# A change to a kernel

A Trainium2 kernel in raw Bass. Each change is traced through the code before it is run; then its result is given, and at the end why.

## The inputs

From the reference program:

~~~python
D_MODEL = 2048
BATCH = 1
SEQ = 512
DEPTH = 1
D_HEAD = 64
N_ATTN_HEADS = D_MODEL // 256
D_VALUE = 2 * D_HEAD
ATTN_WIDTH = N_ATTN_HEADS * D_VALUE
CONV_WIDTH = D_MODEL // 2
CONV_SIZE = 3
Q_BLOCK = 128
ROPE_THETA = 10000.0
NORM_EPS = 1e-5
DEEPNORM_ALPHA = (2.0 * DEPTH) ** 0.25
DEEPNORM_BETA = (8.0 * DEPTH) ** -0.25
SEG_WIDTHS = (ATTN_WIDTH, ATTN_WIDTH, ATTN_WIDTH, ATTN_WIDTH,
              CONV_WIDTH, CONV_WIDTH, CONV_WIDTH, CONV_WIDTH,
              D_MODEL, D_MODEL)
IN_WIDTH = sum(SEG_WIDTHS)
SEG_SPLITS = tuple(int(v) for v in np.cumsum(SEG_WIDTHS)[:-1])
kernel_name = "hybrid_diffattn_shortconv_gated_deepnorm"
_drawn_inputs = setup_inputs
def setup_inputs(seed: int = 0) -> dict:
    key = jax.random.key(seed)
    ks = jax.random.split(key, 20)
    f32 = jnp.float32
    L, D = DEPTH, D_MODEL
    nrm = lambda k, shape: jax.random.normal(k, shape, f32)
    x = nrm(ks[0], (BATCH, SEQ, D))
    c = nrm(ks[1], (BATCH, D))
    positions = jnp.broadcast_to(jnp.arange(SEQ, dtype=jnp.int32), (BATCH, SEQ))
    w_mod = nrm(ks[2], (L, D, 3 * D)) * (0.2 * D ** -0.5)
    b_mod = nrm(ks[3], (L, 3 * D)) * 0.02
    col_scale = jnp.concatenate([
        jnp.full((w,), DEEPNORM_BETA if i in (2, 6) else 1.0, f32)
        for i, w in enumerate(SEG_WIDTHS)])
    w_in = nrm(ks[4], (L, D, IN_WIDTH)) * (D ** -0.5) * col_scale
    lq1 = nrm(ks[5], (L, D_HEAD)) * 0.1
    lk1 = nrm(ks[6], (L, D_HEAD)) * 0.1
    lq2 = nrm(ks[7], (L, D_HEAD)) * 0.1
    lk2 = nrm(ks[8], (L, D_HEAD)) * 0.1
    subln_gain = 1.0 + 0.02 * nrm(ks[9], (L, D_VALUE))
    conv_w = nrm(ks[10], (L, CONV_SIZE, CONV_WIDTH)) * (CONV_SIZE ** -0.5)
    w_proj_a = nrm(ks[11], (L, ATTN_WIDTH, D)) * (DEEPNORM_BETA * ATTN_WIDTH ** -0.5)
    w_proj_b = nrm(ks[12], (L, CONV_WIDTH, D)) * (DEEPNORM_BETA * CONV_WIDTH ** -0.5)
    w_out = nrm(ks[13], (L, D, D)) * (DEEPNORM_BETA * D ** -0.5)
    ln_gain = 1.0 + 0.02 * nrm(ks[14], (L, D))
    ln_bias = 0.02 * nrm(ks[15], (L, D))
    return {"x": x, "c": c, "positions": positions, "w_mod": w_mod, "b_mod": b_mod,
            "w_in": w_in, "lambda_q1": lq1, "lambda_k1": lk1, "lambda_q2": lq2,
            "lambda_k2": lk2, "subln_gain": subln_gain, "conv_w": conv_w,
            "w_proj_a": w_proj_a, "w_proj_b": w_proj_b, "w_out": w_out,
            "ln_gain": ln_gain, "ln_bias": ln_bias}
def setup_inputs(seed=0):
    import zlib
    import numpy as np
    out = dict(_drawn_inputs(seed))
    spreads = {}
    factors = {'b_mod': 8.0,
     'lambda_q1': 200.0,
     'lambda_k1': 8.0,
     'lambda_q2': 8.0,
     'lambda_k2': 8.0,
     'subln_gain': 111.29,
     'conv_w': 4.026,
     'w_proj_a': 3.367,
     'w_proj_b': 4.109,
     'ln_gain': 21.425,
     'ln_bias': 21.331}
    for name, (base, spread) in spreads.items():
        noise = np.random.default_rng([zlib.crc32(name.encode()), seed]).standard_normal(out[name].shape)
        drawn = base * np.exp(spread * noise) if base else spread * noise
        out[name] = __import__('jax').numpy.asarray(drawn.astype(out[name].dtype))
    for name, factor in factors.items():
        out[name] = (out[name] * factor).astype(out[name].dtype)
    return out
~~~

## The kernel

This version passes the check below. Parts that the changes do not touch are left out, as marked.

~~~python
from contextlib import ExitStack
import itertools
import numpy as np
import concourse.bass as bass
from concourse import mybir
F32 = mybir.dt.float32
F32R = mybir.dt.float32r
I32 = mybir.dt.int32
ALU = mybir.AluOpType
ACT = mybir.ActivationFunctionType
AX = mybir.AxisListType
P = 128
D = 2048
T = 512
KT = D // P
HEADS = 8
DH = 64
SEG = 1024
NT = T // P
COLS = 512
GATE_A, GATE_B = 8 * SEG, 8 * SEG + D
EPS = 1e-5
ALPHA = 2.0 ** 0.25
LAMBDA_INIT = 0.8 - 0.6
BIG = 3.0e38
RAW_START = 4
BASE = 1
GROUPS = 8
G_COLS = 2 * P
MOD_CHUNKS = 4
MOD_STEPS = 4
SCALE_SLOTS = 8
# ... lines 33 to 46 stand in the diff
HEAD0 = HQ + 8
FIRST_BLOCKS = 4
G_TILES = 3
# ... lines 50 to 55 left out
FULL, SHORT = 2, 2
LATE_TILES = FULL * 4
S0, S_BLOCK0 = B0 + FULL * MERGE_HALVES, B_BLOCK0 + FULL * MERGE_BLOCKS
# ... lines 59 to 65 stand in the diff
TURNED_AT = {3: (0, 0), 2: (1, 0), 0: (1, 384), 1: (2, 0)}
PROB_AT = {3: 0, 2: 512, 0: 896, 1: 1024}
PACKED = 1280
# ... lines 69 to 78 left out
def decoder_block(nc, x, xT, cT, positions, w_mod, b_mod, b_cols, w_in, lams, gain, conv_w, w_tail,
                  ln_gain, ln_bias, consts, out):
    ctx = ExitStack()
    with ctx:
        def sb(name, shape, dt=F32, scope=None):
            return (scope or ctx).enter_context(nc.sbuf_tensor(name, shape, dt))
        def sem(name):
            return ctx.enter_context(nc.semaphore(name))
# ... lines 87 to 96 left out
        neg_lam = sb("neg_lam", [P, 1])
        row_max = sb("row_max", [P, 8])
        neg_max = sb("neg_max", [P, 8])
        row_sum = sb("row_sum", [P, 8])
# ... lines 101 to 120 stand in the diff
            place.close()
# ... lines 122 to 128 stand in the diff
                                        ("lam_in", [P, 4, DH], F32)])
        (bias_acc, bias_w, ya, gate_in, q_raw, q_rot, k_raw, k_rot, g_b, v_hi, z_a, e_a, prob0, prob1,
         prob_t, o_f, prod, mix) = stage([
            ("bias_acc", [P, SPILLED * P], F32), ("bias_w", [P, COLS], F32), ("ya", [P, HEADS, T], F32), ("gate_in", [P, D // 2], F32),
# ... lines 133 to 139 left out
        _, q_hi, q_lo, k_hi, k_lo, v_lo, _, pt_lo, pt_hi = stage([
# ... lines 141 to 145 left out
        _, sq_hi, sq_lo = stage([("before_sq", [P, (4 + HEADS) * T + D // 2 + 8 * T + 2 * PACKED], F32),
                                 ("sq_hi", [P, T], F32R), ("sq_lo", [P, T], F32R)])
        cb_f, cc_f = prob1[:, 0:T], prob1[:, T:2 * T]
# ... lines 149 to 157 stand in the diff
        g_raw = nc.dram_tensor("g_raw", (SPILLED * P, T), F32, kind="Internal").ap().rearrange(
            "(n p) t -> p n t", p=P)
        g_late = nc.dram_tensor("g_late", (HEADS * P, T), F32, kind="Internal").ap().rearrange(
            "(n p) t -> p n t", p=P)
        def scale_in(c):
            at = (c % SCALE_SLOTS) * MOD_STEPS * G_COLS
            return w_mod_in[:, at:at + MOD_STEPS * G_COLS].rearrange("p (k c) -> p k c", k=MOD_STEPS)
        def shift_in(d):
            at = (d % SHIFT_SLOTS) * MOD_STEPS * COLS
            return w_mod_in[:, at:at + MOD_STEPS * COLS].rearrange("p (k c) -> p k c", k=MOD_STEPS)
# ... lines 168 to 173 stand in the diff
        small_in = sem("small_in")
        ones_set = sem("ones_set")
# ... lines 176 to 207 left out
        raw_landed = [sem("raw_landed0"), sem("raw_landed1")]
        hi_ready = sem("hi_ready")
        lo_ready = sem("lo_ready")
        half_done = sem("half_done")
        bank_full = [sem(f"bank_full{n}") for n in range(3)]
        bank_drained = [sem(f"bank_drained{n}") for n in range(4)]
# ... lines 214 to 239 left out
        ya_done = sem("ya_done")
# ... lines 241 to 249 stand in the diff
        y_ready = sem("y_ready")
# ... lines 251 to 254 left out
        def _(pool):
            def store(n, first, tiles, source):
                pool.dma_start(g_raw[:, first:first + tiles, :], source).then_inc(g_stored[n], 16)
# ... lines 258 to 301 left out
            pool.wait_ge(late_stored, 16 * HEADS)
# ... lines 303 to 308 stand in the diff
                sp.wait_ge(lo_ready, i * (2 * per) + (2 * (u - 1) + RAW_START))
            def head_unit(s, col, raw_slot):
                rows = w_in[s * 4 * P:(s + 1) * 4 * P, :]
                for n, group in enumerate((0, SEG, GATE_B + LATE_TILES * P, 3 * SEG)):
                    sp.dma_start(raw[:, raw_slot, :, n * P:(n + 1) * P],
                                 rows[:, bass.ds(col + group, P)].rearrange("(k p) c -> p k c", p=P)
                                 ).then_inc(raw_landed[raw_slot], 16)
# ... lines 316 to 323 left out
            def first_tile(k):
                sp.dma_start(x_in[:, k, :], xT[k * P:(k + 1) * P, :]).then_inc(x_landed[0] if k else first_x, 16)
                row = w_in[k * P:(k + 1) * P, GATE_A:GATE_A + (4 + G_TILES) * P]
# ... lines 327 to 347 left out
            def plain_unit(w, r, col, i, per, unit):
                wait_raw(i, per, unit)
                sp.dma_start(raw[:, unit % 2], w[r * 4 * P:(r + 1) * 4 * P, bass.ds(col, COLS)].rearrange(
                    "(k p) c -> p k c", p=P)).then_inc(raw_landed[unit % 2], 64)
# ... lines 352 to 437 left out
            with sp.Fori(0, FULL) as i:
                for s in range(4):
                    plain_unit(w_in, s, i * COLS + GATE_B, i, 6, B0 // 2 + s)
                for s in (4, 5):
                    plain_unit(w_tail, s + 2, i * COLS, i, 6, B0 // 2 + s)
# ... lines 443 to 452 stand in the diff
            sp.wait_ge(stored, 16 * Y_COUNT[-1])
        @block.scalar
        def _(act):
            def copy(dst, src):
                return act.activation(dst, src, ACT.Copy)
# ... lines 458 to 463 left out
            def round_at(first, i, per, s):
                act.wait_ge(half_done, i * per + (first + s - LEAD + BASE))
                round_raw(first + s, i, per)
# ... lines 467 to 652 left out
            for s in range(MERGE_HALVES):
                round_at(A0, 0, 0, s + LEAD)
                if s == 7:
                    for n in range(4):
# ... lines 657 to 661 left out
                        act.activation(h[:, SPILLED + n, :], acc[:, n, :], ACT.Sigmoid
                                       ).then_inc(bank_drained[n], 1)
            for e in range(ENDS):
                for s in range(4):
                    round_at(A_END0, 0, 0, 4 * e + s + LEAD)
                    if s == 0:
                        act.wait_ge(bias_ready, 1)
                        act.wait_ge(g_back[e], 16)
# ... lines 670 to 678 stand in the diff
                    if s == 7:
                        act.wait_ge(y_split, 2 * HEADS)
                        for n in range(4):
                            act.wait_ge(h_ready, i * 4 + BASE)
                            if n < 3:
                                act.wait_ge(bank_full[n], i * 2 + (B_BLOCK0 + 1))
                            else:
                                act.wait_ge(half_done, i * MERGE_HALVES + (B0 + 8 + BASE))
                            act.activation(sig_b[:, n, :], acc[:, n, :], ACT.Sigmoid
# ... lines 688 to 725 stand in the diff
            def own(ins):
                ins.then_inc(step, 1)
                count[1] += 1
            def settle(i=0, per=0):
                dve.wait_ge(step, i * per + (count[0] + count[1]))
            def close(per, times=1):
                assert per == count[1], (per, count)
                count[0] += per * times
                count[1] = 0
            def lo_half(first, i, per, s):
                dve.wait_ge(hi_ready, i * per + (first + s + 1))
                f = first + s
                width = G_TILES * P if f < 2 * GROUPS and f % 2 else COLS
                ins = dve.tensor_tensor(w_lo[:, f % SLOTS, :, 0:width],
                                        raw[:, (f // 2) % 2, 2 * (f % 2):2 * (f % 2) + 2, 0:width],
                                        w_hi[:, f % SLOTS, :, 0:width].bitcast(F32), ALU.subtract)
                ins.then_inc(lo_ready, 1)
# ... lines 743 to 750 left out
            def sum_chunk(q, n, rows, width, sums):
                for a in range(MOD_STEPS):
                    e = MOD_STEPS * (MOD_CHUNKS * q + n) + a
                    dst = mod_sum[:, q % 2, a % sums, 0:width]
                    scale = c_col[:, MOD_STEPS * n + a:MOD_STEPS * n + a + 1]
# ... lines 756 to 1124 left out
            for n in range(4):
                dve.wait_ge(gate_reduced, 1)
                own(dve.tensor_scalar(gate[:, n * 512:(n + 1) * 512], misc[:, :] if n == 3 else sc[:, n, :],
                                      float(P), None, ALU.mult))
            dve.wait_ge(half_done, B0 + BASE)
# ... lines 1130 to 1139 stand in the diff
                for n in range(4):
                    if n < 3:
                        dve.wait_ge(bank_full[n], i * 2 + (B_BLOCK0 + 2))
                    else:
                        dve.wait_ge(half_done, i * MERGE_HALVES + (B0 + MERGE_HALVES + BASE))
                    dve.wait_ge(bank_drained[n], i * 2 + (B_BLOCK0 + 1 + BASE))
                    dve.tensor_tensor(sig_b[:, n, :], acc[:, n, :], sig_b[:, n, :], ALU.mult
                                      ).then_inc(bank_drained[n], 1)
                for n in range(4):
                    dve.wait_ge(bank_drained[n], i * 2 + (B_BLOCK0 + 2 + BASE))
                    tile = h[:, bass.ds(i * 4 + n, 1), :].rearrange("p a t -> p (a t)")
# ... lines 1151 to 1162 stand in the diff
                    else:
                        dve.wait_ge(half_done, S0 + 4 * (e + 1) + BASE)
                    dve.wait_ge(sig_ready, SPILLED + 4 * e + n + 1)
                    dve.tensor_tensor(sig_b[:, n, :], acc[:, n, :], sig_b[:, n, :], ALU.mult
                                      ).then_inc(bank_drained[n], 1)
                for n in range(4):
# ... lines 1169 to 1218 stand in the diff
                    dve.scalar_tensor_tensor(res[:, t, c0:c1], res[:, t, c0:c1], rstd[:, t:t + 1],
                                             ln_b[:, c0:c1], ALU.mult, ALU.add).then_inc(y_ready, 1)
        @block.tensor
        def _(pe):
            def three(dst, a_hi, a_lo, b_hi, b_lo, first, last):
                pe.matmul(dst, a_hi, b_hi, start=first, stop=False)
                pe.matmul(dst, a_hi, b_lo, start=False, stop=False)
                return pe.matmul(dst, a_lo, b_hi, start=False, stop=last)
            def half(first, i, per, s, block0, blocks, at, n_halves, m_hi, m_lo, tokens=False):
                pe.wait_ge(lo_ready, i * per + (first + s + 1 + RAW_START))
                slot = (first + s) % SLOTS
                for n in range(4):
                    if at == 0:
                        pe.wait_ge(bank_drained[n], i * blocks + block0 + BASE)
                    for kk in range(2):
                        k = 2 * at + kk
                        cols = slice(n * P, (n + 1) * P)
                        ends = at == 0 and kk == 0, at == n_halves - 1 and kk == 1
                        if tokens:
                            ins = three(acc[:, n, :], m_hi[:, k, cols], m_lo[:, k, cols],
                                        w_hi[:, slot, kk, :], w_lo[:, slot, kk, :], *ends)
                        else:
                            ins = three(acc[:, n, :], w_hi[:, slot, kk, cols], w_lo[:, slot, kk, cols],
                                        m_hi[:, k, :], m_lo[:, k, :], *ends)
                    if n == 3:
                        ins.then_inc(half_done, 1)
                    elif at == n_halves - 1:
                        ins.then_inc(bank_full[n], 1)
            def gate_half(g):
                f = 2 * g + 1
                pe.wait_ge(lo_ready, f + 1 + RAW_START)
                for n in range(G_TILES):
                    cols = slice(n * P, (n + 1) * P)
# ... lines 1252 to 1327 left out
            def attend(i, s):
# ... lines 1329 to 1352 left out
                if s == 6:
                    pe.wait_ge(v_split, i + 1)
                    pe.wait_ge(pt_ready, i + 1 + BASE)
                    for j in range(NT - 1):
                        at = slice(PROB_AT[3 - j], PROB_AT[3 - j] + T - j * P)
# ... lines 1358 to 1392 left out
            for n in range(4):
                dst = misc[:, :] if n == 3 else sc[:, n, :]
# ... lines 1395 to 1397 left out
            with pe.Fori(0, FULL) as i:
# ... lines 1399 to 1401 left out
                for s in range(8, 12):
                    half(B0, i, MERGE_HALVES, s, B_BLOCK0 + 1, 2, s - 8, 4, y_hi, y_lo)
# ... lines 1404 to 1432 stand in the diff
    from concourse.bass_utils import run_bass_kernel_spmd
# ... lines 1434 to 1452 left out
    ins, sent = {}, {}
# ... lines 1454 to 1456 left out
        ins[name] = nc.dram_tensor(f"in_{name}", v.shape, mybir.dt.from_np(v.dtype), kind="ExternalInput").ap()
# ... lines 1458 to 1461 left out
~~~

## The check

Each version is built for the chip and then run in the instruction-level simulator with its race detector on. The run must end, and the outputs must be finite and agree with the reference within bounds. A version can fail by a data race, a semaphore race, a deadlock, NaN or inf, wrong values, a read of memory that it has not written, or a refusal by the build. The simulator fills memory that was never written with NaN and refuses most reads of bytes that still belong to an earlier tile.

## Change 1, to the kernel above

~~~diff
--- before.py
+++ after.py
@@ -33,14 +33,12 @@
 SHIFT_SLOTS = 4
 SHIFTS = D // COLS
 SCALE_STEPS = GROUPS * MOD_CHUNKS * MOD_STEPS
-Y_PARTS = (((0, 1024), (1024, 2048)),) * (NT - 1) + (((0, 1024), (1024, 1664), (1664, 2048)),)
+Y_PARTS = (((0, 1024), (1024, 2048)), ((0, 1024), (1024, 1664), (1664, 2048)))
 Y_COUNT = tuple(itertools.accumulate(len(parts) for parts in Y_PARTS))
-SHARED = 2
 LEAD = 3
 SLOTS = 4
 HC_HALVES, HC_BLOCKS = 16, 2
 MERGE_HALVES, MERGE_BLOCKS = 12, 2
-OUT_HALVES, OUT_BLOCKS = 8, 1
 G2 = GROUPS * 2 + 2
 V0 = G2 + 8
 HQ = V0 + 16
@@ -59,7 +57,18 @@
 BIAS_PIECES = 6
 SHIFT_BEFORE = (G2 + 1, G2 + 4, G2 + 7, V0 + 3)
 O0, O_BLOCK0 = S0 + SHORT * 4, S_BLOCK0 + SHORT
-HALVES = O0 + (D // COLS) * OUT_HALVES
+A11_B11, S1_T1, S2_T2, S3_T3, A22_T4, A12_B21, S4_B22 = range(7)
+MID = D // 2
+HT = T // 2
+HK = KT // 2
+PIECES = {S1_T1: (0, 1), S2_T2: (1, 1), S3_T3: (0, 0), A22_T4: (1, 0), A12_B21: (1, 0), S4_B22: (1, 1)}
+LAST_ORDER = (4, 5, 6, 7, 0, 1, 2, 3)
+def step_of(m, i):
+    return O0 + HK * m + i
+def piece_of(m, i):
+    return HK * (m - 1) + i
+def t_count(m, i):
+    return HK * (m - 1) + i + 1
 PHASE_TILES = ((3, 2), (1, 0))
 SCORE_AT = {(0, 3): (0, 0), (0, 2): (1, 0), (1, 3): (2, 0), (1, 2): (3, 0),
             (0, 1): (0, 0), (0, 0): (0, 256), (1, 1): (1, 0), (1, 0): (1, 256)}
@@ -101,20 +110,25 @@
         stats = sb("stats", [P, NT, D // COLS, 6])
         mean_var = sb("mean_var", [P, NT, 2])
         rstd = sb("rstd", [P, NT])
-        sb("to_grid", [P, 4])
+        shifted = sb("shifted", [P, NT])
         raw = sb("raw", [P, 2, 4, COLS])
         w_hi = sb("w_hi", [P, SLOTS, 2, COLS], F32R)
         w_lo = sb("w_lo", [P, SLOTS, 2, COLS], F32R)
+        def stage(name_shapes):
+            scope = ExitStack()
+            made = [sb(n, s, d, scope) for n, s, d in name_shapes]
+            scope.close()
+            return made
+        a_hi, a_lo, chain = stage([("a_hi", [P, 2, HK, HT], F32R), ("a_lo", [P, 2, HK, HT], F32R),
+                                   ("chain", [P, HK, 2, COLS], F32)])
+        _, s3 = stage([("before_s3", [P, 3, HK, HT], F32), ("s3", [P, HK, HT], F32)])
+        _, ln_g, ln_b, x21, x11 = stage([("before_ln", [P, 4 * HK, HT], F32), ("ln_g", [P, D], F32),
+                                         ("ln_b", [P, D], F32), ("x21", [P, 2, MID], F32), ("x11", [P, 2, MID], F32)])
         act_hi = sb("act_hi", [P, KT, T], F32R)
         act_lo = sb("act_lo", [P, KT, T], F32R)
         gate = sb("gate", [P, D])
         cos = sb("cos", [P, T])
         sin = sb("sin", [P, T])
-        def stage(name_shapes):
-            scope = ExitStack()
-            made = [sb(n, s, d, scope) for n, s, d in name_shapes]
-            scope.close()
-            return made
         with ExitStack() as place:
             mod_sum = sb("mod_sum", [P, 2, 2, COLS], F32, place)
             g_out = sb("g_out", [P, 4, T], F32, place)
@@ -122,7 +136,7 @@
         with ExitStack() as place:
             sig_b = sb("sig_b", [P, 4, T], F32, place)
             place.close()
-        ln_g, ln_b = stage([("ln_g", [P, D], F32), ("ln_b", [P, D], F32)])
+        x_right, s_in = stage([("x_right", [P, 2, MID], F32), ("s_in", [P, HK, HT], F32)])
         yb = sb("yb", [P, HEADS, T])
         x_in, w_mod_in, lam_in = stage([("x_in", [P, KT, T], F32),
                                         ("w_mod_in", [P, SHIFT_SLOTS * MOD_STEPS * COLS], F32),
@@ -149,9 +163,9 @@
         z_b, e_b, o_sq, rms = q_raw, q_rot, k_raw, k_rot
         h, y_hi, y_lo = stage([("h", [P, KT, T], F32), ("y_hi", [P, HEADS, T], F32R),
                                ("y_lo", [P, HEADS, T], F32R)])
-        res, w_end_hi, w_end_lo, gated = stage([
-            ("res", [P, NT, D], F32), ("w_end_hi", [P, 2, 2, COLS], F32R), ("w_end_lo", [P, 2, 2, COLS], F32R),
-            ("gated", [P, NT, COLS], F32)])
+        _, res = stage([("before_res", [P, KT, T], F32), ("res", [P, NT, D], F32)])
+        w_end_hi, w_end_lo = stage([("w_end_hi", [P, HK // 2, 2, COLS], F32R), ("w_end_lo", [P, HK // 2, 2, COLS], F32R)])
+        gated = cos, sin
         acc = ctx.enter_context(nc.psum_tensor("acc", [P, 4, COLS], F32))
         sc = ctx.enter_context(nc.psum_tensor("sc", [P, 3, 512], F32))
         misc = ctx.enter_context(nc.psum_tensor("misc", [P, 512], F32))
@@ -168,6 +182,29 @@
         def scores(m, t, first, last):
             b, c0 = SCORE_AT[m, t]
             return misc[:, c0 + first:c0 + last] if b == 3 else sc[:, b, c0 + first:c0 + last]
+        def ring(r):
+            return raw[:, (r // 2) % 2, 2 * (r % 2):2 * (r % 2) + 2, :]
+        def bank(m, j):
+            if m % 2 == 0:
+                return acc[:, j, :]
+            return misc[:, :] if j == 3 else sc[:, j, :]
+        def quarter_of(name, tok, c):
+            r, q = {"C11": (0, 0), "C12": (0, 1), "C21": (1, 0), "C22": (1, 1)}[name]
+            return res[:, 2 * r + tok, q * MID + c * COLS:q * MID + (c + 1) * COLS]
+        def row_of(name, tok):
+            r, q = {"C11": (0, 0), "C12": (0, 1), "C21": (1, 0), "C22": (1, 1)}[name]
+            return res[:, 2 * r + tok, q * MID:(q + 1) * MID]
+        def activations(m, b):
+            ks, late = slice(4 * b, 4 * b + 4), slice(HK + 4 * b, HK + 4 * b + 4)
+            if m == A11_B11:
+                return h[:, ks, 0:HT]
+            if m == A22_T4:
+                return h[:, late, HT:T]
+            if m == A12_B21:
+                return h[:, late, 0:HT]
+            if m == S3_T3:
+                return s3[:, ks, :]
+            return s_in[:, ks, :]
         ident = cst[:, C_IDENT:C_IDENT + P]
         mask = cst[:, C_MASK:C_MASK + P]
         b_in = sem("b_in")
@@ -241,9 +278,26 @@
         yb_done = sem("yb_done")
         y_split = sem("y_split")
         h_ready = sem("h_ready")
-        h_hi_ready = sem("h_hi_ready")
-        h_split = sem("h_split")
-        late_in = sem("late_in")
+        chain_in = [sem(f"chain_in{n}") for n in range(4)]
+        piece_in = [sem(f"piece_in{n}") for n in range(SLOTS)]
+        t_made = sem("t_made")
+        s_made = sem("s_made")
+        a_hi_ready = sem("a_hi_ready")
+        a_lo_ready = sem("a_lo_ready")
+        m_full = sem("m_full")
+        m_copied = sem("m_copied")
+        m_added = sem("m_added")
+        c_made = sem("c_made")
+        c_gated = sem("c_gated")
+        x_parts = {name: sem(f"x_{name}_in") for name in ("C11", "C12", "C21", "C22")}
+        x_scaled = sem("x_scaled")
+        x_used = sem("x_used")
+        left_made = sem("left_made")
+        ln_in = sem("ln_in")
+        shift_made = sem("shift_made")
+        z_made = sem("z_made")
+        normed = sem("normed")
+        stored_late = sem("stored_late")
         step = sem("step")
         var_ready = sem("var_ready")
         std_ready = sem("std_ready")
@@ -303,6 +357,64 @@
             for e in range(SHORT):
                 pool.wait_ge(h_ready, LATE_TILES + 4 * e + BASE)
                 pool.dma_start(sig_b[:, :, :], g_late[:, 4 * e:4 * e + 4, :]).then_inc(late_back[e], 16)
+            def wait_piece(r):
+                pool.wait_ge(piece_in[r % SLOTS], 16 * (r // SLOTS + 1))
+            for i in range(HK):
+                wait_piece(piece_of(S1_T1, i))
+                pool.wait_ge(chain_in[i // 2], 16)
+                pool.wait_ge(lo_ready, step_of(A11_B11, i) + 1 + RAW_START)
+                pool.tensor_tensor(chain[:, i], ring(piece_of(S1_T1, i)), chain[:, i], ALU.subtract).then_inc(t_made, 1)
+            for i in range(HK):
+                wait_piece(piece_of(S2_T2, i))
+                pool.wait_ge(t_made, t_count(S1_T1, i))
+                pool.wait_ge(lo_ready, step_of(S1_T1, i) + 1 + RAW_START)
+                pool.tensor_tensor(chain[:, i], ring(piece_of(S2_T2, i)), chain[:, i], ALU.subtract).then_inc(t_made, 1)
+            for i in range(HK):
+                wait_piece(piece_of(S3_T3, i))
+                pool.wait_ge(t_made, t_count(S2_T2, i))
+                at = ring(piece_of(S3_T3, i))
+                pool.tensor_tensor(at, chain[:, i], at, ALU.subtract).then_inc(t_made, 1)
+            pool.wait_ge(m_added, 4)
+            pool.wait_ge(m_copied, 8)
+            for tok in range(2):
+                pool.tensor_tensor(row_of("C12", tok), row_of("C21", tok), row_of("C22", tok), ALU.add).then_inc(c_made, 1)
+            for i in range(HK):
+                wait_piece(piece_of(A22_T4, i))
+                pool.wait_ge(t_made, t_count(S3_T3, i))
+                pool.wait_ge(lo_ready, step_of(S2_T2, i) + 1 + RAW_START)
+                pool.tensor_tensor(chain[:, i], chain[:, i], ring(piece_of(A22_T4, i)), ALU.subtract).then_inc(t_made, 1)
+            pool.wait_ge(m_added, 8)
+            for tok in range(2):
+                pool.tensor_tensor(row_of("C22", tok), row_of("C22", tok), row_of("C21", tok), ALU.add).then_inc(c_made, 1)
+            def times_gate(name, q):
+                for tok in range(2):
+                    pool.tensor_tensor(row_of(name, tok), row_of(name, tok), gate[:, q * MID:(q + 1) * MID], ALU.mult
+                                       ).then_inc(c_gated, 1)
+            pool.wait_ge(c_made, 4)
+            times_gate("C22", 1)
+            times_gate("C12", 1)
+            pool.wait_ge(x_scaled, 1)
+            pool.wait_ge(c_gated, 4)
+            for tok in range(2):
+                pool.tensor_tensor(row_of("C12", tok), row_of("C12", tok), x_right[:, tok, :], ALU.add
+                                   ).then_inc(left_made, 1)
+            pool.wait_ge(m_added, 12)
+            times_gate("C21", 0)
+            pool.wait_ge(m_added, 16)
+            times_gate("C11", 0)
+            pool.wait_ge(ln_in, 32)
+            for n, t in enumerate((2, 3)):
+                pool.wait_ge(z_made, n + 1)
+                for c0 in (0, MID):
+                    pool.tensor_tensor(res[:, t, c0:c0 + MID], res[:, t, c0:c0 + MID], ln_g[:, c0:c0 + MID], ALU.mult
+                                       ).then_inc(normed, 1)
+                for e, c0 in enumerate((0, MID)):
+                    pool.wait_ge(normed, 4 * n + e + 1)
+                    pool.tensor_tensor(res[:, t, c0:c0 + MID], res[:, t, c0:c0 + MID], ln_b[:, c0:c0 + MID], ALU.add
+                                       ).then_inc(normed, 1)
+                pool.wait_ge(normed, 4 * n + 4)
+                pool.dma_start(out[t * P:(t + 1) * P, :], res[:, t, :]).then_inc(stored_late, 16)
+            pool.wait_ge(stored_late, 32)
         @block.sync
         def _(sp):
             def wait_raw(i, per, u):
@@ -443,10 +555,48 @@
             for e in range(SHORT):
                 for s in range(2):
                     plain_unit(w_tail, 6 + s, (FULL + e) * COLS, 0, 0, S0 // 2 + 2 * e + s)
-            with sp.Fori(0, D // COLS) as i:
-                for s in range(4):
-                    plain_unit(w_tail, s, i * COLS, i, 4, O0 // 2 + s)
-            for t in range(NT):
+            sp.wait_ge(half_done, S0 + BASE)
+            for n in range(4):
+                sp.dma_start(chain[:, 2 * n:2 * n + 2, :, :].rearrange("p k a c -> p k (a c)"),
+                             w_tail[2 * n * P:2 * (n + 1) * P, 0:MID].rearrange("(k p) c -> p k c", p=P)
+                             ).then_inc(chain_in[n], 16)
+            def piece(m, i):
+                r = piece_of(m, i)
+                if r < SLOTS:
+                    f = O0 - SLOTS + (r - O0) % SLOTS
+                    sp.wait_ge(lo_ready, f + 1 + RAW_START)
+                else:
+                    before, e = (r - SLOTS) // HK + 1, (r - SLOTS) % HK
+                    if before in (S3_T3, A12_B21, S4_B22):
+                        sp.wait_ge(lo_ready, step_of(before, e) + 1 + RAW_START)
+                    else:
+                        sp.wait_ge(t_made, t_count(before, e))
+                row, col = PIECES[m]
+                k = row * HK + (LAST_ORDER[i] if m == S4_B22 else i)
+                sp.dma_start(ring(r), w_tail[k * P:(k + 1) * P, col * MID:(col + 1) * MID].rearrange(
+                    "p (a c) -> p a c", a=2)).then_inc(piece_in[r % SLOTS], 16)
+            def x_part(dst, name, r, q):
+                sp.dma_start(dst, x[2 * r * P:2 * (r + 1) * P, q * MID:(q + 1) * MID].rearrange(
+                    "(t p) c -> p t c", p=P)).then_inc(x_parts[name], 16)
+            for m in range(S1_T1, S4_B22 + 1):
+                for i in range(HK):
+                    piece(m, i)
+                    if (m, i) == (S2_T2, 3):
+                        sp.wait_ge(h_ready, KT + BASE)
+                        x_part(x_right[:, :, :], "C22", 1, 1)
+                    if (m, i) == (A12_B21, 4):
+                        sp.wait_ge(lo_ready, step_of(A22_T4, HK - 1) + 1 + RAW_START)
+                        x_part(x21[:, :, :], "C21", 1, 0)
+                    if (m, i) == (A12_B21, 5):
+                        sp.wait_ge(x_used, 2)
+                        x_part(x_right[:, :, :], "C12", 0, 1)
+                    if (m, i) == (A12_B21, 6):
+                        sp.dma_start(ln_g[:, :], ln_gain.broadcast_to([P, D])).then_inc(ln_in, 16)
+                    if (m, i) == (A12_B21, 7):
+                        sp.dma_start(ln_b[:, :], ln_bias.broadcast_to([P, D])).then_inc(ln_in, 16)
+                    if (m, i) == (S4_B22, 3):
+                        x_part(x11[:, :, :], "C11", 0, 0)
+            for t in range(2):
                 for n, (c0, c1) in enumerate(Y_PARTS[t]):
                     sp.wait_ge(y_ready, Y_COUNT[t] - len(Y_PARTS[t]) + n + 1)
                     sp.dma_start(out[t * P:(t + 1) * P, c0:c1], res[:, t, c0:c1]).then_inc(stored, 16)
@@ -670,9 +820,47 @@
                         for n in range(4 * e, 4 * e + 4):
                             act.activation(h[:, n, :], h[:, n, :], ACT.Sigmoid, bias=mod[:, KT + n:KT + n + 1]
                                            ).then_inc(sig_ready, 1)
-            def h_hi(k):
-                act.wait_ge(h_ready, 4 * (k // 4 + 1) + BASE)
-                copy(act_hi[:, k, :], h[:, k, :]).then_inc(h_hi_ready, 1)
+            def out_hi(m, i):
+                f = step_of(m, i)
+                if m == A11_B11:
+                    act.wait_ge(chain_in[i // 2], 16)
+                    source = chain[:, i]
+                elif m in (S1_T1, S2_T2, A22_T4):
+                    act.wait_ge(t_made, t_count(m, i))
+                    source = chain[:, i]
+                else:
+                    r = piece_of(m, i)
+                    if m == S3_T3:
+                        act.wait_ge(t_made, t_count(m, i))
+                    else:
+                        act.wait_ge(piece_in[r % SLOTS], 16 * (r // SLOTS + 1))
+                    source = ring(r)
+                place = w_hi[:, f % SLOTS]
+                if m == S4_B22 and i < HK // 2:
+                    act.wait_ge(a_lo_ready, 2 * A12_B21 + 2)
+                    act.wait_ge(s_made, 6)
+                    place = w_end_hi[:, i]
+                elif m == S4_B22:
+                    act.wait_ge(half_done, f - 2 * SLOTS + 1 + BASE)
+                else:
+                    act.wait_ge(half_done, f - LEAD + BASE)
+                copy(place, source).then_inc(hi_ready, 1)
+            def hi_part(m, b):
+                if m == A11_B11:
+                    act.wait_ge(half_done, S0 + BASE)
+                    act.wait_ge(h_ready, 4 * (b + 1) + BASE)
+                if m >= 2:
+                    act.wait_ge(half_done, step_of(m - 1, 0) + BASE)
+                if m in (S1_T1, S2_T2, S4_B22, S3_T3):
+                    act.wait_ge(s_made, {S1_T1: 0, S2_T2: 2, S4_B22: 4, S3_T3: 6}[m] + b + 1)
+                copy(a_hi[:, m % 2, 4 * b:4 * b + 4, :], activations(m, b)).then_inc(a_hi_ready, 1)
+            def keep(m, name):
+                for j in range(4):
+                    if j < 3:
+                        act.wait_ge(m_full, 3 * m + j + 1)
+                    else:
+                        act.wait_ge(half_done, step_of(m + 1, 0) + BASE)
+                    copy(quarter_of(name, j // 2, j % 2), bank(m, j)).then_inc(m_copied, 1)
             with act.Fori(0, FULL) as i:
                 for s in range(MERGE_HALVES):
                     round_at(B0, i, MERGE_HALVES, s + LEAD)
@@ -688,38 +876,70 @@
                                            ).then_inc(bank_drained[n], 1)
             for e in range(SHORT):
                 for s in range(4):
-                    round_at(S0, 0, 0, 4 * e + s + LEAD)
+                    if 4 * e + s + LEAD < 4 * SHORT:
+                        round_at(S0, 0, 0, 4 * e + s + LEAD)
+                    else:
+                        out_hi(A11_B11, 4 * e + s + LEAD - 4 * SHORT)
                     if s == 0:
                         act.wait_ge(late_back[e], 16)
                         for n in range(4):
                             act.activation(sig_b[:, n, :], sig_b[:, n, :], ACT.Sigmoid).then_inc(sig_ready, 1)
-                    if e == 0:
-                        act.wait_ge(half_done, S0 + BASE)
-                        h_hi(2 * s)
-                        h_hi(2 * s + 1)
-                    else:
-                        h_hi(8 + s)
-            for k in range(KT - 4, KT):
-                h_hi(k)
-            act.wait_ge(half_done, O0 + BASE)
-            act.wait_ge(h_split, KT)
-            act.dma_start(res[:, :, :], x.rearrange("(t p) d -> p t d", p=P)).then_inc(late_in, 16)
-            act.dma_start(ln_g[:, :], ln_gain.broadcast_to([P, D])).then_inc(late_in, 16)
-            act.dma_start(ln_b[:, :], ln_bias.broadcast_to([P, D])).then_inc(late_in, 16)
-            with act.Fori(0, D // COLS - 1) as i:
-                for s in range(OUT_HALVES):
-                    round_at(O0, i, OUT_HALVES, s + LEAD)
-            last = D // COLS - 1
-            for s in range(LEAD, SHARED + SLOTS):
-                round_at(O0, last, OUT_HALVES, s)
-            for n in range(2):
-                f = O0 + last * OUT_HALVES + SHARED + SLOTS + n
-                act.wait_ge(raw_landed[(f // 2) % 2], 64 * (f // 4 + 1))
-                copy(w_end_hi[:, n], raw[:, (f // 2) % 2, 2 * n:2 * n + 2, :]).then_inc(hi_ready, 1)
-            for t in range(NT):
-                act.wait_ge(var_ready, t + 1)
+                    elif e == 0 and s < 3:
+                        hi_part(A11_B11, s - 1)
+            out_hi(A11_B11, 3)
+            hi_part(S1_T1, 0)
+            out_hi(A11_B11, 4)
+            hi_part(S1_T1, 1)
+            for i in range(5, HK):
+                out_hi(A11_B11, i)
+            for i in range(5):
+                out_hi(S1_T1, i)
+            keep(A11_B11, "C11")
+            hi_part(S2_T2, 0)
+            out_hi(S1_T1, 5)
+            hi_part(S2_T2, 1)
+            for i in (6, 7):
+                out_hi(S1_T1, i)
+            for i in range(5):
+                out_hi(S2_T2, i)
+            keep(S1_T1, "C22")
+            out_hi(S2_T2, 5)
+            hi_part(S3_T3, 0)
+            out_hi(S2_T2, 6)
+            hi_part(S3_T3, 1)
+            out_hi(S2_T2, 7)
+            for m in (S3_T3, A22_T4):
+                for i in range(5):
+                    out_hi(m, i)
+                hi_part(m + 1, 0)
+                out_hi(m, 5)
+                hi_part(m + 1, 1)
+                for i in (6, 7):
+                    out_hi(m, i)
+            for i in range(4):
+                out_hi(A12_B21, i)
+            act.wait_ge(x_parts["C12"], 16)
+            act.activation(x_right[:, :, :], x_right[:, :, :], ACT.Copy, scale=ALPHA).then_inc(x_scaled, 1)
+            out_hi(A12_B21, 4)
+            hi_part(S4_B22, 0)
+            out_hi(A12_B21, 5)
+            hi_part(S4_B22, 1)
+            for i in (6, 7):
+                out_hi(A12_B21, i)
+            for i in range(HK):
+                out_hi(S4_B22, i)
+            def root(n, t):
+                act.wait_ge(var_ready, n + 1)
                 act.activation(rstd[:, t:t + 1], mean_var[:, t, 1:2], ACT.Sqrt, bias=eps_col[:, 0:1]
                                ).then_inc(std_ready, 1)
+            for n, t in enumerate((2, 3)):
+                root(n, t)
+            for n, t in enumerate((2, 3)):
+                act.wait_ge(shift_made, n + 1)
+                act.activation(res[:, t, :], res[:, t, :], ACT.Identity, scale=rstd[:, t:t + 1],
+                               bias=shifted[:, t:t + 1]).then_inc(z_made, 1)
+            for t in range(2):
+                root(2 + t, t)
         @block.vector
         def _(dve):
             count = [0, 0]
@@ -1130,10 +1350,70 @@
             dve.wait_ge(yb_done, HEADS + BASE)
             split_y(yb)
             close(4 + HEADS)
-            def h_lo(k):
-                dve.wait_ge(h_hi_ready, k + 1)
-                dve.tensor_tensor(act_lo[:, k, :], h[:, k, :], act_hi[:, k, :].bitcast(F32), ALU.subtract
-                                  ).then_inc(h_split, 1)
+            def out_lo(m, i):
+                f = step_of(m, i)
+                dve.wait_ge(hi_ready, f + 1)
+                source = chain[:, i] if m in (A11_B11, S1_T1, S2_T2, A22_T4) else ring(piece_of(m, i))
+                end = m == S4_B22 and i < HK // 2
+                dve.tensor_tensor(w_end_lo[:, i] if end else w_lo[:, f % SLOTS], source,
+                                  (w_end_hi[:, i] if end else w_hi[:, f % SLOTS]).bitcast(F32), ALU.subtract
+                                  ).then_inc(lo_ready, 1)
+            def lo_part(m, b):
+                dve.wait_ge(a_hi_ready, 2 * m + b + 1)
+                ks = slice(4 * b, 4 * b + 4)
+                dve.tensor_tensor(a_lo[:, m % 2, ks, :], activations(m, b), a_hi[:, m % 2, ks, :].bitcast(F32),
+                                  ALU.subtract).then_inc(a_lo_ready, 1)
+            def sums_of_h(m, b):
+                ks, late = slice(4 * b, 4 * b + 4), slice(HK + 4 * b, HK + 4 * b + 4)
+                if m == S1_T1:
+                    dve.wait_ge(h_ready, HK + 4 * b + 4 + BASE)
+                    ins = dve.tensor_tensor(s_in[:, ks, :], h[:, ks, HT:T], h[:, late, HT:T], ALU.add)
+                if m == S2_T2:
+                    dve.wait_ge(a_lo_ready, 2 * S1_T1 + b + 1)
+                    ins = dve.tensor_tensor(s_in[:, ks, :], s_in[:, ks, :], h[:, ks, 0:HT], ALU.subtract)
+                if m == S4_B22:
+                    dve.wait_ge(a_lo_ready, 2 * S2_T2 + b + 1)
+                    ins = dve.tensor_tensor(s_in[:, ks, :], h[:, late, 0:HT], s_in[:, ks, :], ALU.subtract)
+                if m == S3_T3:
+                    dve.wait_ge(half_done, step_of(S2_T2, 0) + BASE)
+                    ins = dve.tensor_tensor(activations(m, b), h[:, ks, 0:HT], h[:, ks, HT:T], ALU.subtract)
+                ins.then_inc(s_made, 1)
+            def wait_full(m, j):
+                if j < 3:
+                    dve.wait_ge(m_full, 3 * m + j + 1)
+                else:
+                    dve.wait_ge(half_done, step_of(m + 1, 0) + BASE)
+            def add_product(m):
+                for j in range(4):
+                    c11, c21 = quarter_of("C11", j // 2, j % 2), quarter_of("C21", j // 2, j % 2)
+                    wait_full(m, j)
+                    if m == S2_T2:
+                        dve.wait_ge(m_copied, j + 1)
+                        ins = dve.tensor_tensor(c21, bank(m, j), c11, ALU.add)
+                    if m == S3_T3:
+                        dve.wait_ge(c_made, 2)
+                        dve.wait_ge(m_added, j + 1)
+                        ins = dve.tensor_tensor(c21, bank(m, j), c21, ALU.add)
+                    if m == A22_T4:
+                        dve.wait_ge(c_made, 4)
+                        dve.wait_ge(m_added, 4 + j + 1)
+                        ins = dve.tensor_tensor(c21, c21, bank(m, j), ALU.subtract)
+                    if m == A12_B21:
+                        dve.wait_ge(m_copied, j + 1)
+                        ins = dve.tensor_tensor(c11, bank(m, j), c11, ALU.add)
+                    ins.then_inc(m_added, 1)
+            def with_x(name, x_tile, gated_before):
+                dve.wait_ge(x_parts[name], 16)
+                for tok in range(2):
+                    dve.wait_ge(c_gated, gated_before + tok + 1)
+                    dve.scalar_tensor_tensor(row_of(name, tok), x_tile[:, tok, :], ALPHA, row_of(name, tok),
+                                             ALU.mult, ALU.add).then_inc(x_used, 1)
+            def stats_of(name, used):
+                r, q = {"C11": (0, 0), "C21": (1, 0), "C22": (1, 1)}[name]
+                for tok in range(2):
+                    dve.wait_ge(x_used, used + tok + 1)
+                    for c in range(2):
+                        own(dve.bn_stats(stats[:, 2 * r + tok, 2 * q + c, :], quarter_of(name, tok, c)))
             with dve.Fori(0, FULL) as i:
                 for s in range(MERGE_HALVES):
                     lo_half(B0, i, MERGE_HALVES, s + LEAD)
@@ -1151,12 +1431,14 @@
                     dve.tensor_tensor(tile, tile, sig_b[:, n, :], ALU.add).then_inc(h_ready, 1)
             for e in range(SHORT):
                 for s in range(4):
-                    lo_half(S0, 0, 0, 4 * e + s + LEAD)
-                    if e == 0:
-                        h_lo(2 * s)
-                        h_lo(2 * s + 1)
+                    if 4 * e + s + LEAD < 4 * SHORT:
+                        lo_half(S0, 0, 0, 4 * e + s + LEAD)
                     else:
-                        h_lo(8 + s)
+                        out_lo(A11_B11, 4 * e + s + LEAD - 4 * SHORT)
+                    if e == 0 and s in (1, 2):
+                        lo_part(A11_B11, s - 1)
+                if e == 1:
+                    sums_of_h(S1_T1, 0)
                 for n in range(4):
                     if n < 3:
                         dve.wait_ge(bank_full[n], S_BLOCK0 + e + 1)
@@ -1169,50 +1451,97 @@
                     dve.wait_ge(bank_drained[n], S_BLOCK0 + e + 1 + BASE)
                     tile = h[:, LATE_TILES + 4 * e + n, :]
                     dve.tensor_tensor(tile, tile, sig_b[:, n, :], ALU.add).then_inc(h_ready, 1)
-            for k in range(KT - 4, KT):
-                h_lo(k)
-            OUT_STEPS = 2 * NT
-            def residual(i, tiles, base):
-                cols = bass.ds(i * COLS, COLS)
-                for t in tiles:
-                    if t < 3:
-                        dve.wait_ge(bank_full[t], i + (O_BLOCK0 + 1))
-                    else:
-                        dve.wait_ge(half_done, i * OUT_HALVES + (O0 + OUT_HALVES + BASE))
-                    dve.wait_ge(h_split, KT)
-                    dve.tensor_tensor(gated[:, t, :], acc[:, t, :], gate[:, cols], ALU.mult
-                                      ).then_inc(bank_drained[t], 1)
-                dve.wait_ge(late_in, 48)
-                for t in tiles:
-                    dve.wait_ge(bank_drained[t], i + (O_BLOCK0 + 1 + BASE))
-                    own(dve.scalar_tensor_tensor(res[:, t, cols], res[:, t, cols], ALPHA,
-                                                 gated[:, t, :], ALU.mult, ALU.add))
-                for t in tiles:
-                    dve.wait_ge(step, base + (count[0] + count[1] - (len(tiles) - 1)))
-                    own(dve.bn_stats(stats[:, t, bass.ds(i, 1), :].rearrange("p a b -> p (a b)"),
-                                     res[:, t, cols]))
-            with dve.Fori(0, D // COLS - 1) as i:
-                for s in range(OUT_HALVES):
-                    lo_half(O0, i, OUT_HALVES, s + LEAD)
-                residual(i, range(NT), i * OUT_STEPS)
-            close(OUT_STEPS, D // COLS - 1)
-            last = D // COLS - 1
-            for s in range(LEAD, SHARED + SLOTS):
-                lo_half(O0, last, OUT_HALVES, s)
-            for n in range(2):
-                f = O0 + last * OUT_HALVES + SHARED + SLOTS + n
-                dve.wait_ge(hi_ready, f + 1)
-                dve.tensor_tensor(w_end_lo[:, n], raw[:, (f // 2) % 2, 2 * n:2 * n + 2, :],
-                                  w_end_hi[:, n].bitcast(F32), ALU.subtract).then_inc(lo_ready, 1)
-            for t in range(NT):
-                residual(last, (t,), 0)
+            out_lo(A11_B11, 3)
+            sums_of_h(S1_T1, 1)
+            out_lo(A11_B11, 4)
+            lo_part(S1_T1, 0)
+            out_lo(A11_B11, 5)
+            lo_part(S1_T1, 1)
+            out_lo(A11_B11, 6)
+            for b in range(2):
+                sums_of_h(S2_T2, b)
+            out_lo(A11_B11, 7)
+            for i in range(5):
+                out_lo(S1_T1, i)
+            lo_part(S2_T2, 0)
+            out_lo(S1_T1, 5)
+            lo_part(S2_T2, 1)
+            out_lo(S1_T1, 6)
+            for b in range(2):
+                sums_of_h(S4_B22, b)
+            out_lo(S1_T1, 7)
+            for i in range(5):
+                out_lo(S2_T2, i)
+            sums_of_h(S3_T3, 0)
+            out_lo(S2_T2, 5)
+            sums_of_h(S3_T3, 1)
+            out_lo(S2_T2, 6)
+            lo_part(S3_T3, 0)
+            out_lo(S2_T2, 7)
+            lo_part(S3_T3, 1)
+            for m in (S3_T3, A22_T4):
+                for i in range(5):
+                    out_lo(m, i)
+                add_product(m - 1)
+                out_lo(m, 5)
+                lo_part(m + 1, 0)
+                out_lo(m, 6)
+                lo_part(m + 1, 1)
+                out_lo(m, 7)
+            out_lo(A12_B21, 0)
+            with_x("C22", x_right, 0)
+            out_lo(A12_B21, 1)
+            stats_of("C22", 0)
+            for i in (2, 3, 4):
+                out_lo(A12_B21, i)
+            add_product(A22_T4)
+            out_lo(A12_B21, 5)
+            lo_part(S4_B22, 0)
+            out_lo(A12_B21, 6)
+            lo_part(S4_B22, 1)
+            out_lo(A12_B21, 7)
+            for i in range(4):
+                out_lo(S4_B22, i)
+            def spread(t):
+                dve.bn_aggr(mean_var[:, t, :], stats[:, t, :, :]).then_inc(var_ready, 1)
+            with_x("C21", x21, 4)
+            stats_of("C21", 2)
+            settle()
+            for t in (2, 3):
+                spread(t)
+            for i in range(4, HK):
+                out_lo(S4_B22, i)
+            add_product(A12_B21)
+            for n, t in enumerate((2, 3)):
+                dve.wait_ge(std_ready, n + 1)
+                own(dve.reciprocal(rstd[:, t:t + 1], rstd[:, t:t + 1]))
+            settle()
+            for t in (2, 3):
+                dve.scalar_tensor_tensor(shifted[:, t:t + 1], mean_var[:, t, 0:1], -1.0, rstd[:, t:t + 1],
+                                         ALU.mult, ALU.mult).then_inc(shift_made, 1)
+            with_x("C11", x11, 6)
+            stats_of("C11", 4)
+            dve.wait_ge(left_made, 2)
+            for j in range(4):
+                t, c = divmod(j, 2)
+                wait_full(S4_B22, j)
+                last = quarter_of("C12", t, c)
+                own(dve.tensor_tensor(gated[c][:, :], bank(S4_B22, j), gate[:, MID + c * COLS:MID + (c + 1) * COLS],
+                                      ALU.mult))
                 settle()
-                dve.bn_aggr(mean_var[:, t, :], stats[:, t, :, :]).then_inc(var_ready, 1)
+                own(dve.tensor_tensor(last, gated[c][:, :], last, ALU.add))
+                settle()
+                own(dve.bn_stats(stats[:, t, 2 + c, :], last))
+                if c == 0:
+                    continue
+                settle()
+                spread(t)
                 for c0, c1 in Y_PARTS[t]:
-                    dve.wait_ge(var_ready, t + 1)
+                    dve.wait_ge(var_ready, 2 + t + 1)
+                    dve.wait_ge(ln_in, 32)
                     own(dve.scalar_tensor_tensor(res[:, t, c0:c1], res[:, t, c0:c1], mean_var[:, t, 0:1],
                                                  ln_g[:, c0:c1], ALU.subtract, ALU.mult))
-                dve.wait_ge(std_ready, t + 1)
+                dve.wait_ge(std_ready, 2 + t + 1)
                 own(dve.reciprocal(rstd[:, t:t + 1], rstd[:, t:t + 1]))
                 settle()
                 for c0, c1 in Y_PARTS[t]:
@@ -1404,29 +1733,42 @@
             for e in range(SHORT):
                 for s in range(4):
                     half(S0, 0, 0, 4 * e + s, S_BLOCK0 + e, 0, s, 4, y_hi, y_lo)
-            with pe.Fori(0, D // COLS - 1) as i:
-                for s in range(OUT_HALVES):
-                    pe.wait_ge(h_split, 2 * s + 2)
-                    half(O0, i, OUT_HALVES, s, O_BLOCK0, 1, s, 8, act_hi, act_lo, tokens=True)
-            last = D // COLS - 1
-            for s in range(SHARED):
-                half(O0, last, OUT_HALVES, s, O_BLOCK0, 1, s, 8, act_hi, act_lo, tokens=True)
-            for t in range(NT):
-                for s in range(SHARED, OUT_HALVES):
-                    pe.wait_ge(lo_ready, O0 + last * OUT_HALVES + s + 1 + RAW_START)
-                    n = s - SHARED - SLOTS
-                    hi, lo = ((w_end_hi[:, n], w_end_lo[:, n]) if n >= 0
-                              else (w_hi[:, (O0 + s) % SLOTS], w_lo[:, (O0 + s) % SLOTS]))
-                    for kk in range(2):
-                        k = 2 * s + kk
-                        cols = slice(t * P, (t + 1) * P)
-                        ins = three(acc[:, t, :], act_hi[:, k, cols], act_lo[:, k, cols],
-                                    hi[:, kk, :], lo[:, kk, :],
-                                    False, s == OUT_HALVES - 1 and kk == 1)
-                if t < 3:
-                    ins.then_inc(bank_full[t], 1)
-                else:
-                    ins.then_inc(half_done, OUT_HALVES - SHARED)
+            def out_products(m, i, j, hi, lo, k):
+                tok, c = divmod(j, 2)
+                cols = slice(tok * P, (tok + 1) * P)
+                ins = three(bank(m, j), a_hi[:, m % 2, k, cols], a_lo[:, m % 2, k, cols], hi[:, c, :], lo[:, c, :],
+                            i == 0, i == HK - 1)
+                if i == HK - 1 and j < 3:
+                    ins.then_inc(m_full, 1)
+                elif j == 3 and (m < S4_B22 or i == HK - 1):
+                    ins.then_inc(half_done, 1 if m < S4_B22 else HK)
+            def wait_bank(m, j):
+                if m == A11_B11:
+                    pe.wait_ge(bank_drained[j], S_BLOCK0 + SHORT + BASE)
+                elif m in (S2_T2, S3_T3):
+                    pe.wait_ge(m_copied, 4 * (m - 2) + j + 1)
+                elif m > S3_T3:
+                    pe.wait_ge(m_added, 4 * (m - 4) + j + 1)
+            for m in range(S4_B22):
+                for i in range(HK):
+                    f = step_of(m, i)
+                    pe.wait_ge(lo_ready, f + 1 + RAW_START)
+                    if i % 4 == 0:
+                        pe.wait_ge(a_lo_ready, 2 * m + i // 4 + 1)
+                    for j in range(4):
+                        if i == 0:
+                            wait_bank(m, j)
+                        out_products(m, i, j, w_hi[:, f % SLOTS], w_lo[:, f % SLOTS], i)
+            pe.wait_ge(a_lo_ready, 2 * S4_B22 + 2)
+            for j in range(4):
+                wait_bank(S4_B22, j)
+                for i in range(HK):
+                    f = step_of(S4_B22, i)
+                    if j == 0:
+                        pe.wait_ge(lo_ready, f + 1 + RAW_START)
+                    hi, lo = ((w_end_hi[:, i], w_end_lo[:, i]) if i < HK // 2
+                              else (w_hi[:, f % SLOTS], w_lo[:, f % SLOTS]))
+                    out_products(S4_B22, i, j, hi, lo, LAST_ORDER[i])
 def kernel(x, c, positions, w_mod, b_mod, w_in, lambda_q1, lambda_k1, lambda_q2, lambda_k2,
            subln_gain, conv_w, w_proj_a, w_proj_b, w_out, ln_gain, ln_bias):
     import concourse.bacc as bacc
~~~

### Trace

1. The diff, in order.
 - Constants: `Y_PARTS` shrinks to two tiles. `SHARED`, `OUT_HALVES`, `HALVES` go. The seven products and `step_of`, `piece_of`, `t_count` arrive.
 - SBUF: `to_grid` becomes `shifted` (same 16 bytes). Stages `a_hi/a_lo/chain`, `s3`, `ln_g/ln_b/x21/x11` go under `act_hi/act_lo`; `x_right/s_in` under `yb`; `res` after `h`; `w_end_*` over `h`; `gated` becomes `cos, sin`.
 - Helpers `ring`, `bank`, `quarter_of`, `activations`; about 30 semaphores replace three.
 - Pool: T sums, C sums, gate, last LayerNorm steps for tiles 2, 3. SP: `chain`, `piece`, x parts, gains. ACT: `out_hi`, `hi_part`, `keep`, roots. DVE: `out_lo`, `lo_part`, sums, products, residual. PE: seven products instead of the old output loop.

2. Is the algebra right? S1 = A21+A22, S2 = S1-A11, S4 = A12-S2, S3 = A11-A21 match `sums_of_h`. `chain` holds B11; then T1 = B12-B11, T2 = B22-T1. T3 is `chain - ring` with piece (0,0), so T2-B11 = B22-B12. T4 = T2-B21. Outputs: C11 = P1, later +A12·B21. C21 = S2T2+P1, from which Pool makes C12 = C21+C22 (C22 holds S1T1). C21 += S3T3, C22 += C21, then C21 -= A22T4. C12 gets S4·B22 at the end. This is the Winograd form.

3. Overlays in bytes per partition. `act_hi`+`act_lo` are 64 KiB. `a_hi` 0-16K, `a_lo` 16-32K, `chain` 32-64K fill them. `s3` lies at 24-32K, which is `a_lo[:,1]`. Does it clobber an operand? Its write waits `half_done` `step_of(S2_T2, 0)+BASE`, after product 1, the last reader of slot 1. Product 3 uses slot 1 as well, so `lo_part(S3_T3)` overwrites `s3` element for element in place, after `a_hi_ready` shows ACT has read it. Sound.

4. `ln_g` covers chain 0-1, `ln_b` 2-3, `x21` 4-5, `x11` 6-7. SP waits `lo_ready` for `step_of(A22_T4, 7)` before `x21`, and the other three loads follow on SP. That `lo_ready` is the last chain read by DVE, and through `hi_ready` by ACT. Closed.

5. `x_right` lies on `sig_b` (8K), `s_in` on the next 8K. Could `sums_of_h(S1_T1, 0)`, issued before the last use of `sig_b`, overwrite it? It touches only the second 8K, the half of `yb` already split. The x load into `x_right` waits `h_ready` KT+BASE, the last `sig_b` read.

6. `w_end_hi/lo`, 16K each, cover `h` (32K). The write waits `a_lo_ready` 12 and `s_made` 6. `s_made` 6 does not include the S3 sums (7, 8), which read `h`. However ACT's own `hi_part(S3_T3)` waited for 7 and 8, and 12 covers the A12 and A22 reads. `res` covers `y_hi/y_lo`; `keep` writes only after `m_full` 1 of product 0, behind PE's last S half.

7. Ring slots. For r<4, f = O0-4+(r-O0)%4 has f≡r mod 4, the same raw quarter. For r=4, before=1, e=0: `t_made` 1. For r=20 (S3, i=4): before 3, e=0, `lo_ready`. For r=28: before 4, e=0, `t_made` 25. For r=47: before 6, e=3. Each names the final reader of piece r-4. `piece_in` slots carry one DMA at a time.

8. Chain in place. T1 waits `lo_ready` of A11 step i; T2 waits that of S1 and `t_made`; T4 waits that of S2 and `t_made` of S3, so T3's read is done too. T3 writes the ring only, and ACT waits its `t_made`.

9. Weight slots. `half_done` f-3 frees f%4. For S4, i>=4, the slot's last user is f-8 because i<4 use `w_end`; f-7 halves are awaited. For S4 PE adds HK at once on j=3; `wait_full(S4_B22, 3)` expects O0+56+BASE, reached exactly. `LAST_ORDER` is applied both in the DMA row and in PE's k.

10. PSUM banks. Even products use `acc`, odd ones `sc/misc`. Product 0 waits `bank_drained` S_BLOCK0+2+BASE; 2 and 3 wait `m_copied` 1-4 and 5-8; 4, 5, 6 wait `m_added` 1-4, 5-8, 9-12. Product 1 has no bank wait. The earlier `sc/misc` readers shown are DVE's gate `tensor_scalar`s, which precede DVE's `lo_ready` increments awaited by PE. The Trainium skill says DVE is strict FIFO; the merge section's waits also sit between.

11. Could the S phase lock? DVE e=1: s=0 does S0+7, s=1..3 do A11 steps 0..2. Step 2 needs `half_done` O0-1+BASE, seven S halves. PE reaches these since the e=0 drain precedes them. `sums_of_h(S1_T1, 0)` waits 12+BASE, given by e=0. ACT's `hi_part(S1_T1, 1)` waits `s_made` 2, made by DVE after `out_lo(A11_B11, 3)`, whose `out_hi` is already issued.

12. A middle stretch: Pool waits `m_added` 4 and `m_copied` 8 before T4. DVE's `add_product(S2_T2)` follows `out_lo(S3_T3, 4)` and needs neither T4 nor Pool's later work. ACT's second `keep` follows `out_hi(S2_T2, 4)`. `add_product(S3_T3)` waits `c_made` 2, made before T4. No cycle.

13. The tightest loop: ACT stops before `out_hi(A12_B21, 4)` for x C12. SP sends it after piece 5, which waits `lo_ready` of step (5,1), and after `x_used` 2. DVE produces both after `with_x("C22")`, which needs `c_gated` 1, 2, from `c_made` 4, from `m_added` 8, finished in the A22 stage. ACT's hi for (5,1) is already issued. It resolves.

14. Counts at the tail. `c_gated`: C22 1-2, C12 3-4, C21 5-6, C11 7-8, matching 0, 4, 6. `x_used` gives 2, 4, 6 against offsets 0, 2, 4. `normed` thresholds 1, 2, 4 and 5, 6, 8 fit. `var_ready` and `std_ready` 1-2 serve tiles 2, 3 and 3-4 serve tiles 0, 1. `Y_COUNT` is 2, 5 and matches SP. `own` counts stay static; `settle` precedes each dependent read.

15. Is row 0/1 of C12 complete when normalised? `left_made` 2 gives gated C12 plus ALPHA·x. DVE adds the gated last product, takes stats, aggregates and applies the gains after `ln_in` 32. C11 stats were counted into the same `settle`. Tiles 2, 3 use z = x·rstd - mean·rstd, then gain and bias on Pool.

16. Operand legality: Pool touches SBUF only, DVE takes one PSUM input, each matmul writes one 512-column bank, and PE operands are written under F32R names. The left-out lines might still name `HALVES` or a removed semaphore; nothing printed does.

17. Forecast: a pass. The riskiest access is `s3` over `a_lo[:,1]`, closed by `dve.wait_ge(half_done, step_of(S2_T2, 0) + BASE)`; next is `w_end_hi` over `h`, closed by `act.wait_ge(a_lo_ready, 2 * A12_B21 + 2)`. Residual doubt lies in the many cross-engine counts and the unseen lines.

Verdict before the run: it passes the check (chance of passing: 82 in 100).

### Result

The version passed the check. It also gave the right result on a Trainium2 chip.

## Why change 1 passed

A near version deadlocked:

~~~text
DeadlockException: Deadlock detected!
simulate(): machine quiescent with 46 timeline(s) still parked — deadlock:
  core 0 I-2020: parked on SemWait { wait: SyncWait { sync_type: semaphore, id: 204, ant_name: Some("piece_in0"), wait_mode: sem_ge_imm, wait_value: Some(192), wait_reg: None }, receive_overhead_ns: 4 }
  core 0 I-341: parked on SemWait { wait: SyncWait { sync_type: semaphore, id: 214, ant_name: Some("m_added"), wait_mode: sem_ge_imm, wait_value: Some(16), wait_reg: None }, receive_overhead_ns: 35 }
[cut]
~~~

From that version to this one:

~~~diff
--- before.py
+++ after.py
@@ -568,5 +568,5 @@
                 else:
                     before, e = (r - SLOTS) // HK + 1, (r - SLOTS) % HK
-                    if before in (S3_T3, A12_B21):
+                    if before in (S3_T3, A12_B21, S4_B22):
                         sp.wait_ge(lo_ready, step_of(before, e) + 1 + RAW_START)
                     else:
~~~

The fragile place is the ring refill inside `piece`. For `S4_B22` the pieces are r = 40 to 47. From r = 44 on, `before` is (44 - 4) // 8 + 1 = 6, which is `S4_B22`, with `e` = 0 to 3. The line `if before in (S3_T3, A12_B21, S4_B22):` makes SP wait on `lo_ready`, which DVE raises after `out_lo(S4_B22, e)` has read the slot.

Without `S4_B22` in that tuple, SP takes `sp.wait_ge(t_made, t_count(before, e))`, which asks for 8 * 5 + 0 + 1 = 41. Pool raises `t_made` only in four loops of eight, so it ends at 32. B22 is used raw in this product, so no T sum frees its slot.

The message fits. `piece_in0` at 192 is 16 * 12, the arrival of piece 44, awaited by `out_hi(S4_B22, 4)`. DVE then very likely stops in `out_lo(S4_B22, 4)`, ahead of `add_product(A12_B21)`, so `m_added` stays at 12 and Pool's wait for 16 never passes. The SP wait itself is not in the printed part of the message; it follows from the code. The deciding rule comes from the code: a wait must not exceed the total its increments can reach.

The trace in hindsight. The forecast was right. Step 7 decided it: its "r=47: before 6, e=3" recounts correctly, (47 - 4) // 8 + 1 = 6 and remainder 3, and `lo_ready` is the branch for that product. It did not state that `t_made` ends at 32, the fact that makes the tuple's last member necessary. Step 17 ranked two overlays as riskiest and did not name this refill.

Step 10 rested partly on left-out lines for the earlier users of `sc` and `misc`, and step 16 left possible leftover names open. The run settles both for the simulator and build, and the chip run gave the right result as well.

To carry over. When a shared ring refill chooses its release semaphore by which product used the slot before, evaluate the choice up to the last refill and compare each wait value with the total that semaphore's increments can reach. A product whose pieces are used raw must be released by something that follows its reader, such as the reader's count; here the count of derived sums gets no increment from it.
